# Start-up of the block: first modulation block on the tensor engine, small-load queues, spatial-weight transposes moved later, weight prefetch across the input projection

A Trainium2 kernel in Tile, reviewed for correctness before it was run.

## The reference

~~~python
import jax
import jax.numpy as jnp
from jax import lax
import numpy as np
D_MODEL = 2048
BATCH = 1
SEQ = 256
DEPTH = 1
CHUNK = 64
EPS = 1e-6
NEG_INF = -1e30
GMLP_BLOCK = 128
GMLP_GROUPS = 8
GMLP_WIDTH = 1024
GMLP_GROUP_DIM = GMLP_WIDTH // GMLP_GROUPS
ATT_HEADS = 16
ATT_HEAD_DIM = 64
ATT_WIDTH = ATT_HEADS * ATT_HEAD_DIM
LEFT_CHUNKS = 8
BAND = LEFT_CHUNKS + 1
MAX_REL = 256
N_BRANCH = 2
IN_COLS = 2 * GMLP_WIDTH + 3 * ATT_WIDTH + N_BRANCH * D_MODEL
N_GROUPS = 4
EXPERTS_PER_GROUP = 8
TOP_K = 2
D_EXPERT = 512
N_MOD = 6
kernel_name = 'hybrid_gmlp_bandattn_hmoe_adaln'
def _rmsnorm(x, g):
    xf = x.astype(jnp.float32)
    y = xf * lax.rsqrt(jnp.mean(xf * xf, axis=-1, keepdims=True) + EPS)
    return (y * g.astype(jnp.float32)).astype(x.dtype)
def _layernorm(x, g, b):
    xf = x.astype(jnp.float32)
    mu = jnp.mean(xf, axis=-1, keepdims=True)
    var = jnp.mean(jnp.square(xf - mu), axis=-1, keepdims=True)
    y = (xf - mu) * lax.rsqrt(var + EPS)
    return (y * g.astype(jnp.float32) + b.astype(jnp.float32)).astype(x.dtype)
def _gmlp_mask():
    pos = np.arange(GMLP_BLOCK)
    return (pos[None, :] // CHUNK) <= (pos[:, None] // CHUNK)
def _rel_index():
    i = np.arange(CHUNK)[:, None, None]
    j = np.arange(BAND)[None, :, None]
    l = np.arange(CHUNK)[None, None, :]
    dist = (LEFT_CHUNKS - j) * CHUNK + i - l
    return (np.clip(dist, -MAX_REL, MAX_REL) + MAX_REL).reshape(CHUNK, BAND * CHUNK).astype(np.int32)
def _spatial_gating(u, v, w_s, b_s, ln_g, ln_b):
    b, s, _ = v.shape
    nb = s // GMLP_BLOCK
    v = _layernorm(v, ln_g, ln_b).reshape(b, nb, GMLP_BLOCK, GMLP_GROUPS, GMLP_GROUP_DIM)
    w = jnp.where(jnp.asarray(_gmlp_mask())[None], w_s, jnp.zeros_like(w_s))
    mixed = jnp.einsum('gts,bnsgc->bntgc', w, v) + b_s.T[:, :, None]
    return u * mixed.reshape(b, s, GMLP_WIDTH)
def _band_attention(q, k, v, rel_table):
    b, s, h, dh = q.shape
    nc = s // CHUNK
    q = q.reshape(b, nc, CHUNK, h, dh)
    pad = ((0, 0), (LEFT_CHUNKS, 0), (0, 0), (0, 0), (0, 0))
    kp = jnp.pad(k.reshape(b, nc, CHUNK, h, dh), pad)
    vp = jnp.pad(v.reshape(b, nc, CHUNK, h, dh), pad)
    scores = jnp.concatenate(
        [jnp.einsum('bcqhd,bckhd->bhcqk', q, kp[:, j:j + nc]) for j in range(BAND)],
        axis=-1).astype(jnp.float32)
    bias = rel_table.astype(jnp.float32)[:, jnp.asarray(_rel_index())]
    scores = scores * (dh ** -0.5) + bias[None, :, None]
    key_chunk = jnp.arange(nc)[:, None] + jnp.arange(BAND)[None, :] - LEFT_CHUNKS
    key_valid = jnp.repeat(key_chunk >= 0, CHUNK, axis=1)
    scores = jnp.where(key_valid[None, None, :, None, :], scores, NEG_INF)
    probs = jax.nn.softmax(scores, axis=-1).astype(v.dtype).reshape(b, h, nc, CHUNK, BAND, CHUNK)
    out = jnp.einsum('bhcqk,bckhd->bcqhd', probs[:, :, :, :, 0], vp[:, 0:nc])
    for j in range(1, BAND):
        out = out + jnp.einsum('bhcqk,bckhd->bcqhd', probs[:, :, :, :, j], vp[:, j:j + nc])
    return out.reshape(b, s, h * dh)
def _hierarchical_moe(h, w_group, w_expert, w1, w3, w2):
    g_logits = (h @ w_group).astype(jnp.float32)
    g_probs = jax.nn.softmax(g_logits, axis=-1)
    _, g_idx = lax.top_k(g_logits, 1)
    g_onehot = jax.nn.one_hot(g_idx[:, 0], N_GROUPS, dtype=jnp.float32)
    g_weight = jnp.sum(g_probs * g_onehot, axis=-1, keepdims=True)
    e_logits = jnp.einsum('nd,gde->nge', h, w_expert).astype(jnp.float32)
    e_sel = jnp.einsum('nge,ng->ne', e_logits, g_onehot)
    e_top, e_idx = lax.top_k(e_sel, TOP_K)
    e_w = jax.nn.softmax(e_top, axis=-1)
    e_weight = jnp.einsum('nk,nke->ne', e_w, jax.nn.one_hot(e_idx, EXPERTS_PER_GROUP, dtype=jnp.float32))
    combine = ((g_weight * g_onehot)[:, :, None] * e_weight[:, None, :]).astype(h.dtype)
    out = jnp.zeros_like(h)
    for g in range(N_GROUPS):
        a = jnp.einsum('nd,edf->nef', h, w1[g])
        bgate = jnp.einsum('nd,edf->nef', h, w3[g])
        act = jax.nn.silu(a) * bgate * combine[:, g, :, None]
        out = out + jnp.einsum('nef,efd->nd', act, w2[g])
    return out
def setup_inputs(seed: int = 0) -> dict:
    key = jax.random.key(seed)
    ks = jax.random.split(key, 24)
    f32 = jnp.float32
    L, D = DEPTH, D_MODEL
    def nrm(k, shape, scale):
        return jax.random.normal(k, shape, f32) * scale
    return {
        'x': nrm(ks[0], (BATCH, SEQ, D), 1.0),
        'c': nrm(ks[1], (BATCH, D), 1.0),
        'ada_w': nrm(ks[2], (L, D, N_MOD * D), 0.5 * D ** -0.5),
        'ada_b': nrm(ks[3], (L, N_MOD * D), 0.02),
        'norm1_g': 1.0 + nrm(ks[4], (L, D), 0.1),
        'w_in': nrm(ks[5], (L, D, IN_COLS), D ** -0.5),
        'gmlp_ln_g': 1.0 + nrm(ks[6], (L, GMLP_WIDTH), 0.1),
        'gmlp_ln_b': nrm(ks[7], (L, GMLP_WIDTH), 0.02),
        'gmlp_w_s': nrm(ks[8], (L, GMLP_GROUPS, GMLP_BLOCK, GMLP_BLOCK), GMLP_BLOCK ** -0.5),
        'gmlp_b_s': 1.0 + nrm(ks[9], (L, GMLP_GROUPS, GMLP_BLOCK), 0.1),
        'rel_bias': nrm(ks[10], (L, ATT_HEADS, 2 * MAX_REL + 1), 0.5),
        'w_branch_a': nrm(ks[11], (L, GMLP_WIDTH, D), GMLP_WIDTH ** -0.5),
        'w_branch_b': nrm(ks[12], (L, ATT_WIDTH, D), ATT_WIDTH ** -0.5),
        'w_out': nrm(ks[13], (L, D, D), D ** -0.5),
        'norm2_g': 1.0 + nrm(ks[14], (L, D), 0.1),
        'w_group': nrm(ks[15], (L, D, N_GROUPS), D ** -0.5),
        'w_expert': nrm(ks[16], (L, N_GROUPS, D, EXPERTS_PER_GROUP), D ** -0.5),
        'w1': nrm(ks[17], (L, N_GROUPS, EXPERTS_PER_GROUP, D, D_EXPERT), D ** -0.5),
        'w3': nrm(ks[18], (L, N_GROUPS, EXPERTS_PER_GROUP, D, D_EXPERT), D ** -0.5),
        'w2': nrm(ks[19], (L, N_GROUPS, EXPERTS_PER_GROUP, D_EXPERT, D), D_EXPERT ** -0.5),
        'final_g': 1.0 + nrm(ks[20], (D,), 0.1),
    }
def reference(x, c, ada_w, ada_b, norm1_g, w_in, gmlp_ln_g, gmlp_ln_b, gmlp_w_s, gmlp_b_s,
              rel_bias, w_branch_a, w_branch_b, w_out, norm2_g, w_group, w_expert, w1, w3, w2,
              final_g):
    b, s, d = x.shape
    cut = [GMLP_WIDTH, 2 * GMLP_WIDTH, 2 * GMLP_WIDTH + ATT_WIDTH,
           2 * GMLP_WIDTH + 2 * ATT_WIDTH, 2 * GMLP_WIDTH + 3 * ATT_WIDTH]
    for layer in range(DEPTH):
        mod = jax.nn.silu(c) @ ada_w[layer] + ada_b[layer]
        shift1, scale1, gate1, shift2, scale2, gate2 = jnp.split(mod[:, None, :], N_MOD, axis=-1)
        h = _rmsnorm(x, norm1_g[layer]) * (1 + scale1) + shift1
        proj = h @ w_in[layer]
        u_a, v_a, q, k, v_b, gates = jnp.split(proj, cut, axis=-1)
        y_a = _spatial_gating(jax.nn.gelu(u_a, approximate=False), jax.nn.gelu(v_a, approximate=False),
                              gmlp_w_s[layer], gmlp_b_s[layer], gmlp_ln_g[layer], gmlp_ln_b[layer])
        y_a = y_a @ w_branch_a[layer]
        hs = (b, s, ATT_HEADS, ATT_HEAD_DIM)
        y_b = _band_attention(q.reshape(hs), k.reshape(hs), v_b.reshape(hs), rel_bias[layer])
        y_b = y_b @ w_branch_b[layer]
        gate_a, gate_b = jnp.split(jax.nn.sigmoid(gates), N_BRANCH, axis=-1)
        mixed = (gate_a * y_a + gate_b * y_b) @ w_out[layer]
        x = x + gate1 * mixed
        h = _rmsnorm(x, norm2_g[layer]) * (1 + scale2) + shift2
        y = _hierarchical_moe(h.reshape(b * s, d), w_group[layer], w_expert[layer],
                              w1[layer], w3[layer], w2[layer]).reshape(b, s, d)
        x = x + gate2 * y
    return _rmsnorm(x, final_g)
_drawn_inputs = setup_inputs
def setup_inputs(seed=0):
    import zlib
    import numpy as np
    out = dict(_drawn_inputs(seed))
    spreads = {}
    factors = {'ada_b': 2.756,
     'gmlp_ln_g': 4.019,
     'gmlp_ln_b': 30.306,
     'gmlp_b_s': 4.245,
     'rel_bias': 3.328}
    for name, (base, spread) in spreads.items():
        noise = np.random.default_rng([zlib.crc32(name.encode()), seed]).standard_normal(out[name].shape)
        drawn = base * np.exp(spread * noise) if base else spread * noise
        out[name] = jnp.asarray(drawn.astype(out[name].dtype))
    for name, factor in factors.items():
        out[name] = (out[name] * factor).astype(out[name].dtype)
    return out
~~~

## The kernel before

This version passed the check below.

Parts that the change does not touch are left out, as marked.

~~~python
import itertools
from contextlib import ExitStack
import concourse.bass as bass
import concourse.tile as tile
from concourse import mybir
from concourse.bass import ds
from concourse.masks import make_identity
from concourse._compat import with_exitstack
F32 = mybir.dt.float32
F32R = mybir.dt.float32r
I32 = mybir.dt.int32
AF = mybir.ActivationFunctionType
ALU = mybir.AluOpType
AX = mybir.AxisListType
P = 128
S = 256
NT = 2
D = 2048
ND = D // P
CH = 64
EPS = 1e-6
NEG = -1e30
GW = 1024
AW = 1024
H = 16
DH = 64
REL = 513
NG = 4
NE = 8
E = NG * NE
FE = 512
CAP = 64
PAIRS = 2 * S
CW = 1024
Q = 4
JQ = D // (Q * P)
BLOCKS = (4, 4, 4, 4)
PACE = (0.75, 1.0, 1.0, 0.8, 0.7, 0.7, 0.7)
LEFT = 2
OUT_CUTS = ((0, 1024), (1024, 512), (1536, 512))
@with_exitstack
def hybrid_block(
# ... lines 43 to 46 left out
    ada_w: bass.AP,
    ada_b: bass.AP,
    norm1_g: bass.AP,
    w_in: bass.AP,
    gmlp_ln_g: bass.AP,
    gmlp_ln_b: bass.AP,
    gmlp_w_s: bass.AP,
    gmlp_b_s: bass.AP,
    rel_bias: bass.AP,
    w_branch_a: bass.AP,
    w_branch_b: bass.AP,
    w_out: bass.AP,
    norm2_g: bass.AP,
    w_group: bass.AP,
    w_expert: bass.AP,
    w1: bass.AP,
    w3: bass.AP,
    w2: bass.AP,
    final_g: bass.AP,
    out: bass.AP,
):
    nc = tc.nc
    sb = ctx.enter_context(tc.tile_pool(name="sb", bufs=1))
    ps = ctx.enter_context(tc.tile_pool(name="ps", bufs=1, space=bass.MemoryType.PSUM))
    dr = ctx.enter_context(tc.tile_pool(name="dr", bufs=1, space=bass.MemoryType.DRAM))
    uid = [0]
    def T(shape, tag, dt=F32):
        uid[0] += 1
        return sb.tile(list(shape), dt, tag=tag, name=f"{tag}_{uid[0]}")
    class Ring:
        def __init__(self, tags):
            self.tags = list(tags)
            self.i = 0
        def next(self):
            self.i = (self.i + 1) % len(self.tags)
            return self.tags[self.i - 1]
        def sb(self, shape, dt=F32):
            return T(shape, self.next(), dt)
        def ps(self, shape=(P, 512)):
            uid[0] += 1
            t = self.next()
            return ps.tile(list(shape), F32, tag=t, name=f"{t}_{uid[0]}")
    raws = Ring(["r0", "r1", "r2", "r3"])
    keep = [lambda ins: ins]
    split = T([P, 4, CW], "W", F32R)
    nsplit = [0]
    closed = [None]
    bk = Ring([f"b{i}" for i in range(7)])
    sk = Ring(["b7"])
    def load(shape, src):
        t = raws.sb(shape)
        keep[0](nc.sync.dma_start(out=t, in_=src))
        return t
    pending = []
    def push(prepare, products):
        prepare()
        if pending:
            pending.pop()()
        pending.append(products)
    def drain():
        if pending:
            pending.pop()()
    sides = []
    def tick():
        for g in list(sides):
            if next(g, "end") == "end":
                sides.remove(g)
    def flush():
        drain()
        while sides:
            tick()
    ident = T([P, P], "ident")
    make_identity(nc, ident)
    ones = T([P, P], "ones")
    nc.vector.memset(ones, 1.0)
    mhalf = T([P, 2], "mhalf")
    nc.vector.memset(mhalf, -0.5)
    xt = [T([P, D], f"x{t}") for t in range(NT)]
    rows = T([P, P], "a2")
    nc.vector.memset(rows, 0.0)
    r0 = 0
    for src in (
        c[0].rearrange("(j p) -> j p", p=P),
        norm1_g[0].rearrange("(j p) -> j p", p=P),
        ada_b[0, 0:D].rearrange("(j p) -> j p", p=P),
        ada_b[0, D : 2 * D].rearrange("(j p) -> j p", p=P),
        gmlp_b_s[0],
    ):
        nc.scalar.dma_start(out=rows[r0 : r0 + src.shape[0], :], in_=src)
        r0 += src.shape[0]
    for t in range(NT):
        nc.scalar.dma_start(out=xt[t], in_=x[0, t * P : (t + 1) * P, :])
    ws = [T([P, 4, P], "a0"), T([P, 4, P], "a1")]
    for i in range(2):
        nc.gpsimd.dma_start(out=ws[i], in_=gmlp_w_s[0, 4 * i : 4 * i + 4].rearrange("g t s -> t g s"))
    cps = bk.ps()
    nc.tensor.transpose(cps[:, 0:P], rows, ident)
    cols = T([P, P], "cols")
    nc.vector.tensor_copy(cols, cps[:, 0:P])
    sc = T([P, ND], "sc")
    nc.scalar.activation(sc, cols[:, 0:ND], AF.Silu)
    g1c = cols[:, 16:32]
    b_shift = cols[:, 32:48]
    b_scale = cols[:, 48:64]
    bsc = cols[:, 64:72]
    sh1 = T([P, ND], "sh1")
    sg1 = T([P, ND], "sg1")
    hx = T([P, ND, S], "dB")
    hh = T([P, ND, S], "dC", F32R)
    hl = T([P, ND, S], "dD", F32R)
    accs = Ring(["f0", "f4"])
    def ada_block(k0, n):
        w = n * P
        acc = accs.sb([P, 2, w])
        nj = 16 // n
        for j0 in range(0, ND, nj):
            rw = raws.sb([P, nj, 2, w])
            for m in range(2):
                nc.sync.dma_start(
                    out=rw[:, :, m, :],
                    in_=ada_w[
                        0, j0 * P : (j0 + nj) * P, m * D + k0 * P : m * D + k0 * P + w
                    ].rearrange("(j p) n -> p j n", p=P),
                )
            yield
            for jj in range(nj):
                j = j0 + jj
                if j == 0:
                    nc.vector.tensor_scalar(acc, rw[:, jj], sc[:, 0:1], None, op0=ALU.mult)
                else:
                    nc.vector.scalar_tensor_tensor(
                        out=acc, in0=rw[:, jj], scalar=sc[:, j : j + 1], in1=acc,
                        op0=ALU.mult, op1=ALU.add,
                    )
                yield
        ks = slice(k0, k0 + n)
        sums = T([P, 2, n], "sums")
        for m in range(2):
            tp = sk.ps()
            for i in range(n):
                nc.tensor.transpose(
                    tp[:, i * P : (i + 1) * P], acc[:, m, i * P : (i + 1) * P], ident
                )
            nc.vector.tensor_reduce(
                out=sums[:, m, :], in_=tp[:, 0:w].rearrange("p (a b) -> p a b", a=n), axis=AX.X, op=ALU.add
            )
        nc.vector.tensor_add(sh1[:, ks], sums[:, 0, :], b_shift[:, ks])
        nc.vector.tensor_add(sg1[:, ks], sums[:, 1, :], b_scale[:, ks])
        nc.vector.scalar_tensor_tensor(
            out=sg1[:, ks], in0=sg1[:, ks], scalar=1.0, in1=g1c[:, ks], op0=ALU.add, op1=ALU.mult
        )
        yield
        for j in range(k0, k0 + n):
            nc.scalar.activation(
                hx[:, j, :], hx[:, j, :], AF.Identity, bias=sh1[:, j : j + 1], scale=sg1[:, j : j + 1]
            )
            nc.scalar.copy(hh[:, j, :], hx[:, j, :])
            nc.vector.tensor_sub(hl[:, j, :], hx[:, j, :], hh[:, j, :].bitcast(F32))
            if j % 2 == 1:
                yield
    def inv_rms(ss, name):
        ve = T([P, NT], f"ve_{name}")
        nc.vector.tensor_scalar(ve, ss, 1.0 / D, EPS, op0=ALU.mult, op1=ALU.add)
        rs = T([P, NT], f"rs_{name}")
        nc.gpsimd.tensor_tensor(out=rs, in0=ve, in1=mhalf, op=ALU.pow)
        return rs
    first = ada_block(0, BLOCKS[0])
    ss1 = T([P, NT], "ss1")
    scr = T([P, D], "e2")
    for t in range(NT):
        nc.scalar.activation(scr, xt[t], AF.Square, accum_out=ss1[:, t : t + 1])
    rs1 = inv_rms(ss1, "n1")
    for t in range(NT):
        nc.scalar.activation(xt[t], xt[t], AF.Copy, scale=rs1[:, t : t + 1])
    for j in range(0, ND, 2):
        tp = bk.ps()
        for jj in range(2):
            for t in range(NT):
                nc.tensor.transpose(
                    tp[:, jj * S + t * P : jj * S + (t + 1) * P],
                    xt[t][:, (j + jj) * P : (j + jj + 1) * P],
                    ident,
                )
        nc.scalar.copy(hx[:, j : j + 2, :], tp.rearrange("p (a b) -> p a b", a=2))
    wsT = T([P, 8, P], "f3")
    for i in range(2):
        tp = bk.ps()
        for g in range(4):
            nc.tensor.transpose(tp[:, g * P : (g + 1) * P], ws[i][:, g, :], ident)
        nc.scalar.copy(wsT[:, 4 * i : 4 * i + 4, :], tp.rearrange("p (a b) -> p a b", a=4))
    nc.gpsimd.memset(wsT[CH:P, :, 0:CH], 0.0)
    for _ in first:
        pass
    def run_steps(lh, ll, w, k0, n, c0, evac, with_ada=None, cw=CW, after=None):
        nhf = cw // 512
        npc = 4096 // cw
        pt = []
        def prods(k, wh, wl, close):
            def f():
                if not pt:
                    pt.extend([bk.ps() for _ in range(nhf)] for _ in range(NT))
                for t in range(NT):
                    a = lh(k)[:, t * P : (t + 1) * P]
                    b = ll(k)[:, t * P : (t + 1) * P]
                    for hf in range(nhf):
                        cs = slice(hf * 512, (hf + 1) * 512)
                        o = pt[t][hf]
                        nc.tensor.matmul(o, a, wh[:, cs], start=(k == k0), stop=False)
                        nc.tensor.matmul(o, b, wh[:, cs], start=False, stop=False)
                        closed[0] = nc.tensor.matmul(o, a, wl[:, cs], start=False, stop=close)
                if close:
                    for t in range(NT):
                        for hf in range(nhf):
                            evac(t, hf, pt[t][hf])
                    if after is not None:
                        after()
                tick()
            return f
        for q in range(k0, k0 + n, npc):
            m = min(npc, k0 + n - q)
            rw = load([P, m, cw], w[q * P : (q + m) * P, c0 : c0 + cw].rearrange("(j p) n -> p j n", p=P))
            if with_ada is not None:
                next(with_ada, None)
            for jj in range(m):
                k = q + jj
                i2 = nsplit[0] % 2
                nsplit[0] += 1
                wh = split[:, i2, 0:cw]
                wl = split[:, 2 + i2, 0:cw]
                def prepare(wh=wh, wl=wl, src=rw[:, jj, :]):
                    nc.scalar.copy(wh, src)
                    nc.vector.tensor_sub(wl, src, wh.bitcast(F32))
                    if with_ada is not None:
                        next(with_ada, None)
                push(prepare, prods(k, wh, wl, k == k0 + n - 1))
    def lh_h(k):
        return hh[:, k, :]
    def ll_h(k):
        return hl[:, k, :]
    win = w_in[0]
    E1 = T([P, 2, NT, AW], "E")
    stage_q = E1[:, 0]
    vsb = E1[:, 1]
    stage_k = T([P, NT, AW], "e2")
    uv = [T([P, NT, GW], "x0"), T([P, NT, GW], "x1")]
    homes = (
        (2 * GW, stage_q, None),
        (2 * GW + AW, stage_k, None),
        (2 * GW + 2 * AW, vsb, None),
        (GW, uv[1], AF.Gelu),
        (0, uv[0], AF.Gelu),
    )
    def home_evac(dst, func, begin, last):
        def f(t, hf, p):
            o = dst[:, t, hf * 512 : (hf + 1) * 512]
            if begin:
                nc.scalar.copy(o, p)
            else:
                nc.vector.tensor_add(o, o, p)
            if last and func is not None and hf == 1:
                nc.scalar.activation(dst[:, t, :], dst[:, t, :], func)
        return f
    def load_bias(dst, half):
        src = rel_bias[0, 8 * half : 8 * half + 8, :]
        nc.gpsimd.dma_start(
            out=dst,
            in_=bass.AP(tensor=src.tensor, offset=src.offset + 129, ap=[[1, P], [REL, 8], [1, S]]),
        )
    sum2 = T([P, 2, Q, JQ], "sum2")
    mod_state = {}
    def ada_units():
        units = [
            (what, m, half, tag)
            for what, m, tags in (
                ("shift", 3, ("f0", "f0")),
                ("scale", 4, ("f0", "f0")),
                ("gate1", 2, ("f4", "f0")),
                ("gate2", 5, ("f4", "f4")),
            )
            for half, tag in enumerate(tags)
        ]
        accs = {}
        def fetch(i, q):
            what, m, half, tag = units[i]
            c0 = m * D + half * CW
            return load(
                [P, 4, CW],
                ada_w[0, q * 512 : (q + 1) * 512, c0 : c0 + CW].rearrange("(j p) n -> p j n", p=P),
            )
        def biased(i):
            return units[i][0] in ("gate1", "gate2") and i < len(units) - 1
        def start(i):
            what, m, half, tag = units[i]
            acc = accs[i] = T([P, CW], tag)
            if biased(i):
                c0 = m * D + half * CW
                nc.gpsimd.memset(acc, 0.0)
                nc.gpsimd.dma_start(out=acc[0:1, :], in_=ada_b[0:1, c0 : c0 + CW])
        pieces = [(i, q) for i in range(len(units)) for q in range(4)]
        fetched = []
        def ahead(n):
            for i, q in pieces[len(fetched) : n]:
                fetched.append(fetch(i, q))
        def left():
            ahead(len(pieces))
            return fetched[-LEFT:], accs[len(units) - 1]
        mod_state["left"] = left
        ahead(1)
        start(0)
        for n, (i, q) in enumerate(pieces[:-LEFT]):
            rw = fetched[n]
            ahead(n + 2)
            if q == 0 and i + 1 < len(units) and units[i + 1][3] != units[i][3]:
                start(i + 1)
            if i not in accs:
                start(i)
            acc = accs[i]
            yield
            for jj in range(4):
                j = 4 * q + jj
                if j == 0 and not biased(i):
                    nc.vector.tensor_scalar(acc, rw[:, 0, :], sc[:, 0:1], None, op0=ALU.mult)
                else:
                    nc.vector.scalar_tensor_tensor(
                        out=acc, in0=rw[:, jj, :], scalar=sc[:, j : j + 1], in1=acc,
                        op0=ALU.mult, op1=ALU.add,
                    )
                if j == ND - 1:
                    finish(units[i][0], units[i][2], acc)
                yield
    def finish(what, half, acc):
        if what in ("shift", "scale"):
            av = acc.rearrange("a (q p j) -> a q j p", q=2, j=JQ)
            for q in range(2):
                tp = sk.ps()
                for j in range(JQ):
                    nc.tensor.transpose(tp[:, j * P : (j + 1) * P], av[:, q, j, :], ident)
                nc.vector.tensor_reduce(
                    out=sum2[:, 0 if what == "shift" else 1, 2 * half + q, :],
                    in_=tp.rearrange("p (a b) -> p a b", a=JQ), axis=AX.X, op=ALU.add,
                )
        elif what == "gate1":
            if half == 0:
                mod_state["gate1"] = T([P, D], "e2")
            for hf in range(2):
                pr = sk.ps()
                nc.tensor.matmul(pr, ones, acc[:, hf * 512 : (hf + 1) * 512], start=True, stop=True)
                o = half * CW + hf * 512
                nc.scalar.copy(mod_state["gate1"][:, o : o + 512], pr)
        else:
            g2 = mod_state["gate2"] = T([P, 2, 512], "f3")
            for a in range(2):
                c0 = 5 * D + CW + a * 512
                nc.gpsimd.dma_start(
                    out=g2[a * CH : (a + 1) * CH, 1, :],
                    in_=ada_b[0, c0 : c0 + 512].partition_broadcast(CH),
                )
            pr = sk.ps()
            for a in range(2):
                nc.tensor.matmul(
                    pr[a * CH : (a + 1) * CH, :], ones[:, 0:CH], acc[:, a * 512 : (a + 1) * 512],
                    start=True, stop=True,
                )
            nc.scalar.copy(g2[:, 0, :], pr)
    def paced(g):
        due = 0.0
        while True:
            due += pace[0]
            while due >= 1.0:
                due -= 1.0
                if next(g, "end") == "end":
                    return
            yield
    pace = [PACE[0]]
    ada = paced(ada_units())
    k0 = 0
    for b, n in enumerate(BLOCKS):
        lastb = b == len(BLOCKS) - 1
        nxt = ada if lastb else ada_block(k0 + n, BLOCKS[b + 1])
        if lastb:
            vecs = T([P, 2, 8, S], "dB")
            lngb = vecs[:, 0].rearrange("p (a b) c -> p a (b c)", a=2)
            bias1 = vecs[:, 1]
            nc.gpsimd.dma_start(out=lngb[:, 0, :], in_=gmlp_ln_g[0].partition_broadcast(P))
            nc.gpsimd.dma_start(out=lngb[:, 1, :], in_=gmlp_ln_b[0].partition_broadcast(P))
            load_bias(bias1, 0)
        for c0, dst, func in homes:
            done = lastb and c0 == homes[-1][0]
            run_steps(
                lh_h, ll_h, win, k0, n, c0, home_evac(dst, func, b == 0, lastb), with_ada=nxt,
                after=(lambda: sides.append(both())) if done else None,
            )
        if not lastb:
            for _ in nxt:
                pass
        k0 += n
    bk = Ring([f"b{i}" for i in range(5)])
    sk = Ring([f"b{i}" for i in range(5, 8)])
    yb = []
    def attention():
        qk = []
        for hp in range(H // 2):
            tp = sk.ps()
            for i, stage in enumerate((stage_q, stage_k)):
                for t in range(NT):
                    nc.tensor.transpose(
                        tp[:, i * S + t * P : i * S + (t + 1) * P], stage[:, t, hp * P : (hp + 1) * P], ident
                    )
            d = T([P, 2, S], f"a{hp}")
            nc.scalar.copy(d, tp.rearrange("p (a b) -> p a b", a=2))
            qk.append(d)
            if hp % 2 == 1:
                yield
        bias2 = stage_q.rearrange("p a (h m) -> p (a h) m", m=S)
        load_bias(bias2, 1)
        spt = T([P, 2, 2, 384], "e2")
        yield
        def scores(hp):
            bias = bias1 if hp < 4 else bias2
            sp = spt[:, hp % 2]
            pss = [sk.ps(), sk.ps()]
            for a in range(2):
                r = slice(a * DH, (a + 1) * DH)
                nc.tensor.matmul(
                    pss[a][:, 0:P], qk[hp][r, 0, 0:P], qk[hp][r, 1, 0:P], start=True, stop=True
                )
            for a in range(2):
                r = slice(a * DH, (a + 1) * DH)
                nc.tensor.matmul(
                    pss[a][:, P:384], qk[hp][r, 0, P:S], qk[hp][r, 1, :], start=True, stop=True
                )
            for a in range(2):
                hi = (2 * hp + a) % 8
                nc.vector.scalar_tensor_tensor(
                    out=sp[:, a, 0:P], in0=pss[a][:, 0:P], scalar=DH**-0.5, in1=bias[:, hi, 127::-1],
                    op0=ALU.mult, op1=ALU.add,
                )
                nc.vector.scalar_tensor_tensor(
                    out=sp[:, a, P:384], in0=pss[a][:, P:384], scalar=DH**-0.5, in1=bias[:, hi, 255::-1],
                    op0=ALU.mult, op1=ALU.add,
                )
            nc.gpsimd.memset(sp[0:CH, :, CH:P], NEG)
            nc.gpsimd.memset(sp[0:CH, :, P + 192 : 384], NEG)
            return sp
        def softmax(sp):
            mx = amx[0].sb([P, 2, 2])
            nc.vector.tensor_reduce(out=mx[:, :, 0:1], in_=sp[:, :, 0:P], axis=AX.X, op=ALU.max)
            nc.vector.tensor_reduce(out=mx[:, :, 1:2], in_=sp[:, :, P:384], axis=AX.X, op=ALU.max)
            nc.vector.tensor_scalar(mx, mx, -1.0, None, op0=ALU.mult)
            sm = amx[1].sb([P, 2, 2])
            cuts = ((0, P), (P, 384))
            for a in range(2):
                for i, (lo, hi) in enumerate(cuts):
                    nc.scalar.activation(
                        sp[:, a, lo:hi], sp[:, a, lo:hi], AF.Exp,
                        bias=mx[:, a, i : i + 1], accum_out=sm[:, a, i : i + 1],
                    )
            nc.vector.reciprocal(sm, sm)
            for a in range(2):
                for i, (lo, hi) in enumerate(cuts):
                    nc.scalar.activation(
                        sp[:, a, lo:hi], sp[:, a, lo:hi], AF.Copy, scale=sm[:, a, i : i + 1]
                    )
        def weighted(hp, sp):
            pT = [T([P, 384], "f2x"), T([P, 384], "f2y")]
            for a in range(2):
                tp = sk.ps()
                for i in range(3):
                    nc.tensor.transpose(
                        tp[:, i * P : (i + 1) * P], sp[:, a, i * P : (i + 1) * P], ident
                    )
                nc.scalar.copy(pT[a], tp[:, 0:384])
            yield
            po = sk.ps()
            for a in range(2):
                r = slice(a * DH, (a + 1) * DH)
                hc = slice((2 * hp + a) * DH, (2 * hp + a + 1) * DH)
                nc.tensor.matmul(po[r, 0:S], vsb[:, 0, hc], pT[a][:, 0:S], start=True, stop=False)
            for a in range(2):
                r = slice(a * DH, (a + 1) * DH)
                hc = slice((2 * hp + a) * DH, (2 * hp + a + 1) * DH)
                nc.tensor.matmul(po[r, P:S], vsb[:, 1, hc], pT[a][:, S:384], start=False, stop=True)
            y = T([P, 2, S], f"a{hp}", F32R)
            nc.scalar.copy(y[:, 0, :], po[:, 0:S])
            nc.vector.tensor_sub(y[:, 1, :], po[:, 0:S], y[:, 0, :].bitcast(F32))
            yb.append(y)
            yield
        pend = None
        for hp in range(H // 2):
            sp = scores(hp)
            yield
            softmax(sp)
            if pend is not None:
                yield from weighted(*pend)
            else:
                yield
            pend = (hp, sp)
        yield from weighted(*pend)
    amx = (Ring(["amx0", "amx1"]), Ring(["asm0", "asm1"]))
    def gmlp():
        u = uv[0]
        v = uv[1]
        for t in range(NT):
# ... lines 550 to 554 left out
            rs = T([P, 1], f"brs{t}")
            nc.vector.tensor_scalar(rs, mv[:, 1:2], EPS, None, op0=ALU.add)
            nc.gpsimd.tensor_tensor(out=rs, in0=rs, in1=mhalf[:, 0:1], op=ALU.pow)
            yield
            nc.vector.tensor_scalar(
                v[:, t, :], v[:, t, :], mv[:, 0:1], rs[:, 0:1], op0=ALU.subtract, op1=ALU.mult
            )
            yield
# ... lines 563 to 567 left out
        for g in range(8):
            gs = slice(g * P, (g + 1) * P)
            pm = sk.ps()
            pv = pm[:, 0:S].rearrange("p (a b) -> p a b", a=NT)
            nc.tensor.matmul(pv, wsT[:, g, :], v[:, :, gs], start=True, stop=True)
            nc.vector.scalar_tensor_tensor(
                out=u[:, :, gs], in0=pv, scalar=bsc[:, g : g + 1], in1=u[:, :, gs],
                op0=ALU.add, op1=ALU.mult,
            )
            yield
    yaT = []
    def both():
        ga, gm = attention(), gmlp()
        live = [ga, gm]
        while live:
            for g in list(live):
                if next(g, "end") == "end":
                    live.remove(g)
            yield
        ya = T([P, 2, 8, S], "E", F32R)
        yaT.append(ya)
        for g in range(0, 8, 2):
            tp = sk.ps()
            for i in range(2):
                for t in range(NT):
                    nc.tensor.transpose(
                        tp[:, i * S + t * P : i * S + (t + 1) * P],
                        uv[0][:, t, (g + i) * P : (g + i + 1) * P],
                        ident,
                    )
            tv = tp.rearrange("p (a b) -> p a b", a=2)
            nc.scalar.copy(ya[:, 0, g : g + 2, :], tv)
            nc.vector.tensor_sub(ya[:, 1, g : g + 2, :], tv, ya[:, 0, g : g + 2, :].bitcast(F32))
            yield
    GO = 2 * GW + 3 * AW
    gates = {}
    def gate_evac(i, half):
        def f(t, hf, p):
            if half not in gates:
                if half == 0:
                    g = T([P, 2, NT, CW], "dB")
                    gates[half] = [g[:, 0], g[:, 1]]
                else:
                    gates[half] = [T([P, NT, CW], "x0"), T([P, NT, CW], "x1")]
            nc.scalar.activation(gates[half][i][:, t, hf * 512 : (hf + 1) * 512], p, AF.Sigmoid)
        return f
    for half in range(2):
        for i in range(2):
            pace[0] = PACE[1 + 2 * half + i]
            run_steps(lh_h, ll_h, win, 0, ND, GO + i * D + half * CW, gate_evac(i, half), with_ada=ada)
    mxT = []
    pace[0] = PACE[5]
# ... lines 620 to 624 left out
    def merge_evac(g):
        def f(t, hf, p):
            cs = slice(hf * 512, (hf + 1) * 512)
            nc.vector.tensor_mul(g[1][:, t, cs], g[1][:, t, cs], p)
            nc.vector.tensor_add(g[0][:, t, cs], g[0][:, t, cs], g[1][:, t, cs])
        return f
    def mixed_transposes(g, k0):
        if not mxT:
            mxT.extend([T([P, ND, S], "dC", F32R), T([P, ND, S], "dD", F32R)])
        for k in range(0, 8, 2):
            tp = sk.ps()
            for i in range(2):
                for t in range(NT):
                    nc.tensor.transpose(
                        tp[:, i * S + t * P : i * S + (t + 1) * P],
                        g[0][:, t, (k + i) * P : (k + i + 1) * P],
                        ident,
                    )
            tv = tp.rearrange("p (a b) -> p a b", a=2)
            ks = slice(k0 + k, k0 + k + 2)
            nc.scalar.copy(mxT[0][:, ks, :], tv)
            nc.vector.tensor_sub(mxT[1][:, ks, :], tv, mxT[0][:, ks, :].bitcast(F32))
            yield
    def branch(w, half, lh, ll, evac, after):
        run_steps(lh, ll, w[0], 0, 8, half * CW, evac, with_ada=ada, after=after)
    R = type("Router", (), {})()
    def router_loads():
        R.we = T([P, NG * P], "f2x")
        R.wg = T([P, NG * P], "f2y")
        nc.gpsimd.dma_start(
            out=R.wg[:, 0:64].rearrange("p (q n) -> p q n", q=Q),
            in_=w_group[0].rearrange("(q p j) g -> p q (j g)", q=Q, j=JQ),
        )
        for g in range(NG):
            nc.gpsimd.dma_start(
                out=R.we[:, g * P : (g + 1) * P].rearrange("p (q n) -> p q n", q=Q),
                in_=w_expert[0, g].rearrange("(q p j) e -> p q (j e)", q=Q, j=JQ),
            )
        for i, src in enumerate((norm2_g[0], ada_b[0, 3 * D : 4 * D], ada_b[0, 4 * D : 5 * D])):
            nc.gpsimd.dma_start(out=cb2[:, i], in_=perm(src))
    def reload_x():
        R.xa = T([P, NT, D], "dB")
        nc.scalar.dma_start(out=R.xa, in_=x[0].rearrange("(t p) d -> p t d", p=P))
        sides.append(router_setup())
    def perm(v):
        return v.rearrange("(q p j) -> p q j", q=Q, j=JQ)
    def local(shape):
        n = 1
        for k in shape[1:]:
            n *= k
        v = R.late[: shape[0], R.used : R.used + n]
        R.used += n
        if len(shape) == 3:
            v = v.rearrange("p (a b) -> p a b", a=shape[1])
        elif len(shape) == 4:
            v = v.rearrange("p (a b c) -> p a b c", a=shape[1], b=shape[2])
        return v
    cb2 = T([P, 3, Q, JQ], "cb2")
# ... lines 683 to 685 left out
    def router_setup():
# ... lines 687 to 694 left out
        R.brow = local([P, 36])
        R.scb = local([P, 4 * LEFT, CH])
        wsh = local([P, 36])
        iotap = local([P, 1])
        wrp = local([P, 576]).rearrange("p (e j) -> p e j", j=ND)
        wr, iota = R.wr, R.iota
        nc.gpsimd.memset(R.late[:, 0:1024], 0.0)
        nc.gpsimd.iota(
            iota, pattern=[[1, 512]], base=0, channel_multiplier=0, allow_small_or_imprecise_dtypes=True
        )
        nc.gpsimd.iota(
            iotap, pattern=[[0, 1]], base=0, channel_multiplier=1, allow_small_or_imprecise_dtypes=True
        )
        yield
# ... lines 709 to 719 left out
        nc.vector.scalar_tensor_tensor(
            out=sg2, in0=sg2, scalar=1.0, in1=cb2[:, 0], op0=ALU.add, op1=ALU.mult
        )
        yield
        wv = wr[:, :, :, 0:36].rearrange("p q j e -> p e (q j)")
        shf = sh2.rearrange("p q j -> p (q j)")
        nc.vector.tensor_mul(wrp, wv, shf.unsqueeze(1).to_broadcast([P, 36, ND]))
        nc.vector.tensor_reduce(out=wsh.unsqueeze(2), in_=wrp, axis=AX.X, op=ALU.add)
        pb = sk.ps()
        nc.tensor.matmul(pb[:, 0:36], ones, wsh, start=True, stop=True)
        nc.vector.tensor_copy(R.brow, pb[:, 0:36])
        yield
        wq = wr.rearrange("p q j n -> p (q j) n")
        nc.vector.tensor_mul(wq, wq, sg2.rearrange("p q j -> p (q j)").unsqueeze(2).to_broadcast([P, ND, 64]))
        yield
        nc.vector.tensor_copy(R.scb, sc[:, ND - 4 * LEFT : ND].unsqueeze(2).to_broadcast([P, 4 * LEFT, CH]))
        nc.vector.tensor_copy(iotaD[:, 0:CH], iota[:, 0:CH])
        nc.vector.tensor_copy(iotaD[:, CH:P], iota[:, 0:CH])
        nc.vector.tensor_scalar(R.tri, iota[:, 0:P], iotap, None, op0=ALU.is_gt)
        nc.vector.tensor_scalar(R.rdn, iota[:, 0:8], -1.0, 16.0, op0=ALU.mult, op1=ALU.add)
        nc.vector.tensor_add(R.fold, ident[:, 0:36], ident[:, CH : CH + 36])
        yield
    router_loads()
    for half in range(2):
        g = gates[half]
        branch(
            w_branch_a, half, lambda k: yaT[0][:, 0, k, :], lambda k: yaT[0][:, 1, k, :],
            mul_evac(g), reload_x if half == 1 else None,
        )
        branch(
            w_branch_b, half, lambda k: yb[k][:, 0, :], lambda k: yb[k][:, 1, :],
            merge_evac(g), lambda g=g, half=half: sides.append(mixed_transposes(g, 8 * half)),
        )
    sk = Ring(["b5", "b6"])
    uid[0] += 1
    pl = ps.tile([P, 512], F32, tag="b7", name=f"pl_{uid[0]}")
    ss2 = T([P, NT, Q], "ss2")
    tmps = Ring(["f2x", "f2y"])
    def split_x1(t, q, hold=lambda ins: ins):
        xv = R.xa[:, t, q * 512 : (q + 1) * 512].rearrange("a (p j) -> a j p", j=JQ)
        if q < 2:
# ... lines 761 to 770 left out
    x1p = {}
    def out_evac(c0, last):
        def f(t, hf, p):
            o = c0 + hf * 512
# ... lines 775 to 785 left out
    def split_later():
        while deferred:
            split_x1(*deferred.pop(0))
            yield
    def pin(ins):
        return tc.keep_in_program_order(ins)
    def route(q):
# ... lines 793 to 829 left out
    filling = []
    def after_out(c0, cw):
        def f():
            while filling:
# ... lines 834 to 894 left out
    V = nc.vector
# ... lines 896 to 1054 left out
    nxe = [0]
    def loads_in(a1, a3, fine=False):
        p1 = a1.rearrange("(q p j) f -> p q j f", q=Q, j=JQ)
        p3 = a3.rearrange("(q p j) f -> p q j f", q=Q, j=JQ)
        for half in range(2):
# ... lines 1060 to 1065 left out
            else:
                for src in (p1, p3):
                    yield load([P, 2, JQ, FE], src[:, 2 * half : 2 * half + 2])
    def load_out(a2, half, fine=False):
        p2 = a2.rearrange("(p j) d -> p j d", j=4)[:, :, half * CW : (half + 1) * CW]
        if not fine:
# ... lines 1072 to 1075 left out
        return w
    def loads_of(a1, a3, a2):
        yield from loads_in(a1, a3)
        for half in range(2):
# ... lines 1080 to 1194 left out
    def halves(b, og):
# ... lines 1196 to 1201 left out
        return oh
    def add(b, oh, sT, ending=None):
        for t in range(NT):
            for a in range(2):
# ... lines 1206 to 1369 left out
_INS = ['x', 'c', 'ada_w', 'ada_b', 'norm1_g', 'w_in', 'gmlp_ln_g', 'gmlp_ln_b', 'gmlp_w_s', 'gmlp_b_s',
        'rel_bias', 'w_branch_a', 'w_branch_b', 'w_out', 'norm2_g', 'w_group', 'w_expert', 'w1', 'w3', 'w2',
        'final_g']
_OUTS = [((1, 256, 2048), 'float32')]
def kernel(**inputs):
# ... lines 1375 to 1381 left out
    for name in _INS:
        a = _np.ascontiguousarray(inputs[name])
        arrays[f"in_{name}_dram"] = a
        args.append(nc.dram_tensor(f"in_{name}_dram", a.shape, _mybir.dt.from_np(a.dtype), kind="ExternalInput").ap())
    for i, (shape, dtype) in enumerate(_OUTS):
        dt = _mybir.dt.from_np(_np.dtype(dtype))
        args.append(nc.dram_tensor(f"out_{i}_dram", shape, dt, kind="ExternalOutput").ap())
# ... lines 1389 to 1393 left out
~~~

## The change

The change shortens the head of the kernel. The first four columns of shift and scale come from accumulating matmuls against a broadcast `silu(c)` instead of a vector-engine chain, and the small loads move to other queues. The normalised activations are scaled and evacuated by two engines. Each input-projection pass fetches the next pass's weights one pass ahead, the first weight row block is loaded before the modulation ends, and the gMLP weight transposes become a side job during the second block.

~~~diff
--- before.py
+++ after.py
@@ -97,8 +97,10 @@
         t = raws.sb(shape)
         keep[0](nc.sync.dma_start(out=t, in_=src))
         return t
     pending = []
+    casts = []
+    fetched = []
     def push(prepare, products):
         prepare()
         if pending:
             pending.pop()()
@@ -114,38 +116,38 @@
     def flush():
         drain()
         while sides:
             tick()
+    rows = T([P, P], "a2")
+    nc.vector.memset(rows, 0.0)
     ident = T([P, P], "ident")
     make_identity(nc, ident)
     ones = T([P, P], "ones")
     nc.vector.memset(ones, 1.0)
     mhalf = T([P, 2], "mhalf")
     nc.vector.memset(mhalf, -0.5)
     xt = [T([P, D], f"x{t}") for t in range(NT)]
-    rows = T([P, P], "a2")
-    nc.vector.memset(rows, 0.0)
-    r0 = 0
-    for src in (
-        c[0].rearrange("(j p) -> j p", p=P),
-        norm1_g[0].rearrange("(j p) -> j p", p=P),
-        ada_b[0, 0:D].rearrange("(j p) -> j p", p=P),
-        ada_b[0, D : 2 * D].rearrange("(j p) -> j p", p=P),
-        gmlp_b_s[0],
-    ):
-        nc.scalar.dma_start(out=rows[r0 : r0 + src.shape[0], :], in_=src)
-        r0 += src.shape[0]
     for t in range(NT):
         nc.scalar.dma_start(out=xt[t], in_=x[0, t * P : (t + 1) * P, :])
-    ws = [T([P, 4, P], "a0"), T([P, 4, P], "a1")]
-    for i in range(2):
-        nc.gpsimd.dma_start(out=ws[i], in_=gmlp_w_s[0, 4 * i : 4 * i + 4].rearrange("g t s -> t g s"))
+    r0 = 0
+    for src, queue in (
+        (c[0].rearrange("(j p) -> j p", p=P), nc.sync),
+        (norm1_g[0].rearrange("(j p) -> j p", p=P), nc.sync),
+        (ada_b[0, 0 : 2 * D].rearrange("(j p) -> j p", p=P), nc.sync),
+        (gmlp_b_s[0], nc.gpsimd),
+    ):
+        small = queue.dma_start(out=rows[r0 : r0 + src.shape[0], :], in_=src)
+        if queue is nc.sync:
+            small_last = small
+        r0 += src.shape[0]
+    nc.scalar.activation(mhalf[:, 1:2], mhalf[:, 0:1], AF.Silu)
+    nc.vector.memset(mhalf[:, 1:2], -0.5)
     cps = bk.ps()
     nc.tensor.transpose(cps[:, 0:P], rows, ident)
     cols = T([P, P], "cols")
     nc.vector.tensor_copy(cols, cps[:, 0:P])
     sc = T([P, ND], "sc")
-    nc.scalar.activation(sc, cols[:, 0:ND], AF.Silu)
+    sc_made = nc.scalar.activation(sc, cols[:, 0:ND], AF.Silu)
     g1c = cols[:, 16:32]
     b_shift = cols[:, 32:48]
     b_scale = cols[:, 48:64]
     bsc = cols[:, 64:72]
@@ -154,12 +156,11 @@
     hx = T([P, ND, S], "dB")
     hh = T([P, ND, S], "dC", F32R)
     hl = T([P, ND, S], "dD", F32R)
     accs = Ring(["f0", "f4"])
-    def ada_block(k0, n):
+    def ada_pieces(k0, n):
         w = n * P
-        acc = accs.sb([P, 2, w])
-        nj = 16 // n
+        nj = 4 if n > 2 or k0 == 0 else 8
         for j0 in range(0, ND, nj):
             rw = raws.sb([P, nj, 2, w])
             for m in range(2):
                 nc.sync.dma_start(
@@ -167,8 +168,54 @@
                     in_=ada_w[
                         0, j0 * P : (j0 + nj) * P, m * D + k0 * P : m * D + k0 * P + w
                     ].rearrange("(j p) n -> p j n", p=P),
                 )
+            yield j0, nj, rw
+    def modulation(ks, sums):
+        nc.vector.tensor_add(sh1[:, ks], sums[:, 0, :], b_shift[:, ks])
+        nc.vector.tensor_add(sg1[:, ks], sums[:, 1, :], b_scale[:, ks])
+        nc.vector.scalar_tensor_tensor(
+            out=sg1[:, ks], in0=sg1[:, ks], scalar=1.0, in1=g1c[:, ks], op0=ALU.add, op1=ALU.mult
+        )
+    def ada_first(n):
+        w = n * P
+        scb = T([P, ND, CH], "f4")
+        nc.vector.tensor_copy(scb, sc.unsqueeze(2).to_broadcast([P, ND, CH]))
+        pick = T([P, 2], "pick")
+        nc.vector.tensor_copy(pick[:, 0:1], ident[:, 0:1])
+        nc.vector.tensor_copy(pick[:, 1:2], ident[:, CH : CH + 1])
+        pacc = bk.ps()
+        for j0, nj, rw in ada_pieces(0, n):
+            for jj in range(nj):
+                j = j0 + jj
+                for m in range(2):
+                    nc.tensor.matmul(
+                        pacc[m * CH : (m + 1) * CH, 0:w], scb[:, j, :], rw[:, jj, m, :],
+                        start=(j == 0), stop=(j == ND - 1),
+                    )
+            yield
+        part = T([P, w], "f0")
+        nc.scalar.copy(part[:, 0:P], pacc[:, 0:P])
+        nc.vector.tensor_copy(part[:, P:w], pacc[:, P:w])
+        for k0, k1 in ((0, 1), (1, n)):
+            tp = sk.ps()
+            for i in range(k0, k1):
+                nc.tensor.matmul(
+                    tp[:, 2 * (i - k0) : 2 * (i - k0) + 2], part[:, i * P : (i + 1) * P], pick,
+                    start=True, stop=True,
+                )
+            modulation(slice(k0, k1), tp[:, 0 : 2 * (k1 - k0)].rearrange("p (a b) -> p b a", b=2))
+            for j in range(k0, k1):
+                s, b = sg1[:, j : j + 1], sh1[:, j : j + 1]
+                nc.scalar.activation(hh[:, j, :], hx[:, j, :], AF.Identity, bias=b, scale=s)
+                full = scr[:, j * S : (j + 1) * S]
+                nc.vector.tensor_scalar(full, hx[:, j, :], s, b, op0=ALU.mult, op1=ALU.add)
+                nc.vector.tensor_sub(hl[:, j, :], full, hh[:, j, :].bitcast(F32))
+        yield
+    def ada_block(k0, n):
+        w = n * P
+        acc = accs.sb([P, 2, w])
+        for j0, nj, rw in ada_pieces(k0, n):
             yield
             for jj in range(nj):
                 j = j0 + jj
                 if j == 0:
@@ -189,58 +236,93 @@
                 )
             nc.vector.tensor_reduce(
                 out=sums[:, m, :], in_=tp[:, 0:w].rearrange("p (a b) -> p a b", a=n), axis=AX.X, op=ALU.add
             )
-        nc.vector.tensor_add(sh1[:, ks], sums[:, 0, :], b_shift[:, ks])
-        nc.vector.tensor_add(sg1[:, ks], sums[:, 1, :], b_scale[:, ks])
-        nc.vector.scalar_tensor_tensor(
-            out=sg1[:, ks], in0=sg1[:, ks], scalar=1.0, in1=g1c[:, ks], op0=ALU.add, op1=ALU.mult
-        )
+        modulation(ks, sums)
         yield
         for j in range(k0, k0 + n):
             nc.scalar.activation(
                 hx[:, j, :], hx[:, j, :], AF.Identity, bias=sh1[:, j : j + 1], scale=sg1[:, j : j + 1]
             )
             nc.scalar.copy(hh[:, j, :], hx[:, j, :])
             nc.vector.tensor_sub(hl[:, j, :], hx[:, j, :], hh[:, j, :].bitcast(F32))
-            if j % 2 == 1:
+            if (j - k0) % 2 == 1 or j == k0 + n - 1:
                 yield
+    def ada_of(k0, n, calls):
+        parts = [n] if n <= 4 else [3, n - 3]
+        blocks, steps = [], 0
+        for m in parts:
+            blocks.append(ada_block(k0, m))
+            steps += (4 if m > 2 else 2) + ND + 1 + (m + 1) // 2
+            k0 += m
+        return hurried(itertools.chain(*blocks), max(1.0, steps / calls))
+    def hurried(g, rate):
+        due = 0.0
+        while True:
+            due += rate
+            while due >= 1.0:
+                due -= 1.0
+                if next(g, "end") == "end":
+                    return
+            yield
     def inv_rms(ss, name):
         ve = T([P, NT], f"ve_{name}")
         nc.vector.tensor_scalar(ve, ss, 1.0 / D, EPS, op0=ALU.mult, op1=ALU.add)
         rs = T([P, NT], f"rs_{name}")
         nc.gpsimd.tensor_tensor(out=rs, in0=ve, in1=mhalf, op=ALU.pow)
         return rs
-    first = ada_block(0, BLOCKS[0])
+    first = ada_first(BLOCKS[0])
+    with tc.issue_after(small_last.ins):
+        next(first)
     ss1 = T([P, NT], "ss1")
     scr = T([P, D], "e2")
-    for t in range(NT):
-        nc.scalar.activation(scr, xt[t], AF.Square, accum_out=ss1[:, t : t + 1])
+    with tc.issue_after(sc_made.ins):
+        for t in range(NT):
+            nc.scalar.activation(scr, xt[t], AF.Square, accum_out=ss1[:, t : t + 1])
     rs1 = inv_rms(ss1, "n1")
     for t in range(NT):
-        nc.scalar.activation(xt[t], xt[t], AF.Copy, scale=rs1[:, t : t + 1])
+        nc.vector.tensor_scalar(xt[t], xt[t], rs1[:, t : t + 1], None, op0=ALU.mult)
+    turned = Ring(["b2", "b3", "b4", "b5", "b6", "b0"])
     for j in range(0, ND, 2):
-        tp = bk.ps()
+        tp = turned.ps()
         for jj in range(2):
             for t in range(NT):
                 nc.tensor.transpose(
                     tp[:, jj * S + t * P : jj * S + (t + 1) * P],
                     xt[t][:, (j + jj) * P : (j + jj + 1) * P],
                     ident,
                 )
-        nc.scalar.copy(hx[:, j : j + 2, :], tp.rearrange("p (a b) -> p a b", a=2))
+        tv = tp.rearrange("p (a b) -> p a b", a=2)
+        if j % 4 == 0:
+            nc.scalar.copy(hx[:, j : j + 2, :], tv)
+        else:
+            nc.vector.tensor_copy(hx[:, j : j + 2, :], tv)
+    with tc.issue_after(small_last.ins):
+        next(first)
+        next(first)
+        early = [raws.sb([P, 4, CW])]
+        nc.sync.dma_start(out=early[0][:, 0, :], in_=w_in[0, 0:P, 2 * GW : 2 * GW + CW])
+        for _ in first:
+            pass
     wsT = T([P, 8, P], "f3")
-    for i in range(2):
-        tp = bk.ps()
-        for g in range(4):
-            nc.tensor.transpose(tp[:, g * P : (g + 1) * P], ws[i][:, g, :], ident)
-        nc.scalar.copy(wsT[:, 4 * i : 4 * i + 4, :], tp.rearrange("p (a b) -> p a b", a=4))
-    nc.gpsimd.memset(wsT[CH:P, :, 0:CH], 0.0)
-    for _ in first:
-        pass
-    def run_steps(lh, ll, w, k0, n, c0, evac, with_ada=None, cw=CW, after=None):
+    def turn_ws():
+        ws = [T([P, 4, P], "a0"), T([P, 4, P], "a1")]
+        with tc.issue_after(casts[-1].ins):
+            for i in range(2):
+                nc.scalar.dma_start(out=ws[i], in_=gmlp_w_s[0, 4 * i : 4 * i + 4].rearrange("g t s -> t g s"))
+        yield
+        for i in range(2):
+            tp = sk.ps()
+            for g in range(4):
+                nc.tensor.transpose(tp[:, g * P : (g + 1) * P], ws[i][:, g, :], ident)
+            nc.scalar.copy(wsT[:, 4 * i : 4 * i + 4, :], tp.rearrange("p (a b) -> p a b", a=4))
+            yield
+        nc.gpsimd.memset(wsT[CH:P, :, 0:CH], 0.0)
+        yield
+    def run_steps(lh, ll, w, k0, n, c0, evac, with_ada=None, cw=CW, after=None, follow=None):
         nhf = cw // 512
         npc = 4096 // cw
+        npc = -(-n // -(-n // npc))
         pt = []
         def prods(k, wh, wl, close):
             def f():
                 if not pt:
@@ -263,9 +345,21 @@
                 tick()
             return f
         for q in range(k0, k0 + n, npc):
             m = min(npc, k0 + n - q)
-            rw = load([P, m, cw], w[q * P : (q + m) * P, c0 : c0 + cw].rearrange("(j p) n -> p j n", p=P))
+            src = w[q * P : (q + m) * P, c0 : c0 + cw].rearrange("(j p) n -> p j n", p=P)
+            if early:
+                rw = early.pop()
+                tc.keep_in_program_order(nc.sync.dma_start(out=rw[:, 1:m, :], in_=src[:, 1:m, :]))
+            elif fetched:
+                rw = fetched.pop()
+            else:
+                rw = load([P, m, cw], src)
+            if follow is not None:
+                nk, nn, nc0 = follow
+                fetched.append(
+                    load([P, nn, cw], w[nk * P : (nk + nn) * P, nc0 : nc0 + cw].rearrange("(j p) n -> p j n", p=P))
+                )
             if with_ada is not None:
                 next(with_ada, None)
             for jj in range(m):
                 k = q + jj
@@ -273,9 +367,9 @@
                 nsplit[0] += 1
                 wh = split[:, i2, 0:cw]
                 wl = split[:, 2 + i2, 0:cw]
                 def prepare(wh=wh, wl=wl, src=rw[:, jj, :]):
-                    nc.scalar.copy(wh, src)
+                    casts.append(nc.scalar.copy(wh, src))
                     nc.vector.tensor_sub(wl, src, wh.bitcast(F32))
                     if with_ada is not None:
                         next(with_ada, None)
                 push(prepare, prods(k, wh, wl, k == k0 + n - 1))
@@ -421,25 +515,32 @@
     ada = paced(ada_units())
     k0 = 0
     for b, n in enumerate(BLOCKS):
         lastb = b == len(BLOCKS) - 1
-        nxt = ada if lastb else ada_block(k0 + n, BLOCKS[b + 1])
+        nxt = ada if lastb else ada_of(k0 + n, BLOCKS[b + 1], len(homes) * (n + -(-n // 4)))
         if lastb:
             vecs = T([P, 2, 8, S], "dB")
             lngb = vecs[:, 0].rearrange("p (a b) c -> p a (b c)", a=2)
             bias1 = vecs[:, 1]
             nc.gpsimd.dma_start(out=lngb[:, 0, :], in_=gmlp_ln_g[0].partition_broadcast(P))
             nc.gpsimd.dma_start(out=lngb[:, 1, :], in_=gmlp_ln_b[0].partition_broadcast(P))
             load_bias(bias1, 0)
-        for c0, dst, func in homes:
+        for h, (c0, dst, func) in enumerate(homes):
             done = lastb and c0 == homes[-1][0]
+            follow = None
+            if h + 1 < len(homes):
+                follow = (k0, n, homes[h + 1][0])
+            elif not lastb:
+                follow = (k0 + n, BLOCKS[b + 1], homes[0][0])
             run_steps(
-                lh_h, ll_h, win, k0, n, c0, home_evac(dst, func, b == 0, lastb), with_ada=nxt,
+                lh_h, ll_h, win, k0, n, c0, home_evac(dst, func, b == 0, lastb), with_ada=nxt, follow=follow,
                 after=(lambda: sides.append(both())) if done else None,
             )
         if not lastb:
             for _ in nxt:
                 pass
+        if b == 0:
+            sides.append(turn_ws())
         k0 += n
     bk = Ring([f"b{i}" for i in range(5)])
     sk = Ring([f"b{i}" for i in range(5, 8)])
     yb = []
~~~

## The check

The check is the build for the chip, then a run in the instruction-level simulator with its race detector on. The run must end, and the outputs must be finite and agree with the reference within bounds. The ways it can end:

A. it passes
B. a data race: two accesses to the same memory (SBUF, PSUM or DRAM) that nothing orders, a PSUM bank conflict among them
C. a semaphore race: a wait that different increments can meet, or an increment or clear that is not ordered with a wait and can change what the wait sees
D. deadlock or hang: instructions wait on each other for ever, whether the build finds the cycle, the simulator stops, or the run times out
E. NaN or inf turns up in an output or on the way
F. wrong values: finite, but they differ from the reference by more than the check allows
G. a read of memory that was never written or still holds another tile's data, or an access out of bounds
H. the build refuses the kernel: no space, an operand or instruction that the hardware rules do not allow, or a check of the builder such as low-precision accumulation
I. the chip stops the program with an error

## The review, before the run

**Raw weight slots `r0`–`r3` (highest risk).** A new raw tile takes the slot of the tile allocated four earlier.
- Set-up gives pieces 0–2 `r0`–`r2`, `early` `r3`, piece 3 `r0`.
- Block 0 then gives home 1 `r1`, ada 0 `r2`, home 2 `r3`, ada 1 `r0`, home 3 `r1`. `hurried` runs at rate max(1, 23/25) = 1, so each of the first four homes consumes exactly one ada piece. Every reused slot has been fully read by then.
- Blocks 1 and 2 repeat this.

The last block runs at pace 0.75. The allocation order is X0, X1, P0, P1, X2, P2, X3, P3, X4, P4.
- P2 is allocated at call 8 and takes X1's slot. X1's `jj` 2 and 3 have not yet been traced.
- P2's load must therefore wait for those two casts and subtractions. They need only X1, already loaded, and free `split` halves, so nothing leads back to P2 and there is no cycle.
- The old code had a sharper crossing: the first gate load took P3's slot before ada steps 19 and 20 had read it. That version passed.
- From P6 on the mapping is unchanged, because both versions make 20 home loads in all.

**`fetched` and `early`.** `early` is popped once, by the first home, whose column `2 * GW` matches the preload. Rows `1:m` follow into the same tile, so all four are written. With n = 4 the `q` loop runs once, so each pass pops one tile and appends one. The last home has `follow = None`, so the gates find the list empty. `ada_units` has its own local `fetched`.

**`pacc` (b1).** Two groups, partitions 0–63 and 64–127, each start at `j == 0`. The Trainium skill's "PSUM — Partial Sum Buffer" gives clearing per bank and 32-partition quadrant, so neither start erases the other. `weighted` already interleaves starts this way. The `turned` ring omits b1, and `bk` next hands out b2–b5, so the bank stays private.

**Split evacuation of `pacc`.** ScalarE and VectorE read disjoint columns of one bank, with no data dependence between the copies. That would collide if left unordered. The tile framework serialises any same-bank pair of two engines within a tensor, so this closes.

**Column extraction.** `pick` selects partitions 0 and 64. Each matmul gives [128, 2], shift then scale, and the `p b a` view indexes them correctly. Later starts in the bank clear bits but not data. `modulation` reads one PSUM operand per instruction.

**`hh`, `hl`, `scr`.** `hh` is the rounded ScalarE affine and `hl` is the VectorE affine minus `hh`, so the sum still carries fp32 precision. `hx` columns 0–3 stay unmodulated, and nothing reads them afterwards. `scr` is bound before the generator reaches it. Its last use precedes `stage_k` in `e2`.

**`rows`.** 16 + 16 + 32 + 8 = 72 rows are loaded. The column offsets 16, 32, 48 and 64 still hold, and the rest is zeroed first.

**`turn_ws`.** It is queued after block 0 and done within five ticks of block 1, long before `gmlp` reads `wsT`. `a0` and `a1` are free until attention. Each transpose tile on b7 is finished inside one step.

**Other slots.** `f4` holds `scb` (1024 floats, its old size). `f0` holds `part`, which is dead before the next `acc`. Only `pick`, 8 bytes per partition, is new space.

**Ordering edges.** Each `issue_after` points at an instruction traced earlier: `small_last`, `sc_made`, the latest cast. Those do not depend on the later work, so no cycle forms. The temporary Silu write to `mhalf[:, 1:2]` is restored before `pow` reads it.

**Least trusted.** The last-block ring crossing deserves the least trust. After it come builder details: `queue is nc.sync` needs a stable engine object, and `sc.unsqueeze(2)` is called on a whole tile.

Chances: A 87%, B 2%, C 1%, D 4%, E 0.5%, F 1.5%, G 1%, H 2.5%, I 0.5%.

Forecast: A

## The result

The version passed the check. It also gave the right result on a Trainium2 chip.

## Why

No earlier try and no run with a part left out is shown, so the reasons below come from the code and from the pass itself. All the slips named are not run.

**Ring `r0`–`r3`.** Every raw tile takes the slot of the tile allocated four before it. In blocks 0 to 2 each home makes five calls on the modulation generator, one in `run_steps` and four in `prepare`. The rate is `max(1.0, steps / calls)`, here 23 steps over 25 calls, so it is 1. Each of a block's first four homes therefore uses up one modulation piece, the fifth runs the three closing steps, and every slot is fully read before its reuse is traced.

The last block runs at pace 0.75, or three steps in four calls. Write X0 to X4 for its home tiles and P0, P1, P2 for the pieces of `ada_units`. The order is X0, X1, P0, P1, X2, P2, so P2 takes X1's slot.
- P2's load is traced at call 8, inside the second home, after that home's `jj` 1 cast.
- The holders, the casts and subtractions of X1's `jj` 2 and 3, come next in code order.
- P2's first reader is step 12, at call 16, in the fourth home.

P2's load waits for those reads of X1, and none of them needs P2. Even in strict program order on each engine the wait ends. A reader of P2 placed ahead of X1's last reads on VectorE would have depended on the scheduler reordering the work.

The version before had that shape. Its first gate tile took P3's slot, and `tensor_sub(wl, src, wh.bitcast(F32))` on that tile was traced before step 20 read P3. It still passed.

**Prefetch list.** With n = 4, `for q in range(k0, k0 + n, npc)` makes one trip, so each home pops one tile and appends at most one. The last home has `follow = None`, so the gates start with an empty list. A block of more than four columns would append the same follow tile on each trip, and every trip after a home's first would pop the next home's weights in place of its own.

`ada_units` makes its own `fetched = []`, so the two lists do not mix. The preload reads columns `2 * GW : 2 * GW + CW`, which is `homes[0]`, and `rw[:, 1:m, :]` fills the rest. Another first entry in `homes` would leave the wrong weight columns in row block 0.

**`pacc`.** Shift accumulates on partitions 0–63 and scale on 64–127, each with `start=(j == 0)`. The Trainium skill's page "PSUM — Partial Sum Buffer" says such a start clears bits only in the quadrants it writes, so the second start leaves the first sum alone. Two narrower sums placed in the same partitions as column ranges of one bank would have let the second start clear the first group's bits.

`turned` leaves out `b1`, so no transpose tile asks for the bank while the sum is open. The two copies into `part` come from ScalarE and VectorE on one bank. The kernel writes no wait between them; the framework's bank tracking orders them, and the race detector found nothing.

**Numbers.** `pick` is one at partitions 0 and `CH`, so each small matmul yields one shift and one scale column. `hh` is rounded from the ScalarE affine, and `hl` is the VectorE affine minus `hh`. Their sum is the VectorE value up to the rounding of `hl`, so a small difference between the two engines' affines cancels.

**Late transposes.** `turn_ws` ends within five ticks, early in block 1. `gmlp` first reads `wsT` after the last home.

**Not settled.** The pass does not show which order the scheduler chose at the ring crossing. It does not show how much margin the value bounds left. It does not show whether the change saved time.

## On a chip

The version also gave the right result on a Trainium2 chip, so nothing is left open for the values of that run. A simulator pass alone would not show the chip's own timing; the Trainium skill's page "PSUM — Partial Sum Buffer" says overlapping accesses by two engines to one bank and quadrant raise an error there, which touches the ScalarE and VectorE copies out of `pacc`. Freedom from that at every timing rests on the framework's ordering, not on a wait in the code.

## The review in hindsight

The forecast of a pass was right. The deciding step was counting the ring at pace 0.75 instead of assuming it matched the blocks before. That count gave "P2 is allocated at call 8 and takes X1's slot", and the review then asked what X1's remaining reads need. Its comparison with the crossing in the version before is also correct and bears most weight, since that version is known to pass.

One link was left short. "so nothing leads back to P2" covers data needs, but the review did not place P2's first reader. Step 12, at call 16, comes well after X1's last read, which closes the case for in-order engines as well.

It also did not work out the new `npc = -(-n // -(-n // npc))` line for the gates and branches. With n = 16 and n = 8 at `cw=CW` it gives 4, as before.

## What to carry to other kernels

When prefetched tiles join a ring that another generator also draws from, count the allocations over every trip at the real pace. For each slot that is reused early, list the outstanding reads of the old tile and the first reader of the new one; check that no outstanding read depends on the new tile, directly or through the order of an engine or a DMA queue. When two accumulations open at once share a PSUM bank and each has its own start, check that each start covers quadrants the other does not write. Check that each pop from a prefetch list takes the tile meant for that pass, and that the list is empty where the next user begins.
